# A change to a kernel

A Trainium2 kernel in raw Bass. Each change is traced through the code before it is run; then its result is given, and at the end why.

## The inputs

From the reference program:

~~~python
D_MODEL = 1024
BATCH = 1
SEQ = 256
DEPTH = 1
CTX_LEN = 256
GRID_W = 64
EPS = 1e-6
N_MOD = 6
GDN_HEADS = 8
GDN_HEAD_DIM = 128
GDN_WIDTH = GDN_HEADS * GDN_HEAD_DIM
GDN_CHUNK = 64
CONV_SIZE = 3
GLA_HEADS = 4
GLA_KEY_DIM = D_MODEL // 2
GLA_VALUE_DIM = D_MODEL
GLA_DK = GLA_KEY_DIM // GLA_HEADS
GLA_DV = GLA_VALUE_DIM // GLA_HEADS
GLA_GATE_RANK = 16
GLA_GATE_NORMALIZER = 16.0
GLA_CHUNK = 64
N_EXPERTS = 32
TOP_K = 4
D_EXPERT = D_MODEL
SWIGLU_LIMIT = 7.0
SWIGLU_ALPHA = 1.702
MOE_BLOCK = 128
IN_SPLITS = (GDN_WIDTH, GDN_WIDTH, GDN_WIDTH, GDN_WIDTH, 2 * GDN_HEADS, 2 * GDN_HEADS,
             GLA_KEY_DIM, GLA_KEY_DIM, GLA_VALUE_DIM, GLA_VALUE_DIM, 2 * GLA_GATE_RANK, 2 * D_MODEL)
D_IN = 4 * GDN_WIDTH + 4 * GDN_HEADS + 2 * GLA_KEY_DIM + 2 * GLA_VALUE_DIM + 2 * GLA_GATE_RANK + 2 * D_MODEL
F32 = jnp.float32
_first_inputs = first_inputs
_narrow_inputs = first_inputs
DEPTH_2 = 2
N_META = 16
A_HEAD_DIM = 64
A_W = D_MODEL // 2
IDX_HEADS = 8
def setup_inputs(seed=0):
    out = dict(first_inputs(seed))
    for name, value in second_inputs(seed + 1).items():
        if name != "x":
            out[name + "_2"] = value
    return out
def setup_inputs(seed=0):
    import zlib
    import numpy as np
    out = dict(_drawn_inputs(seed))
    spreads = {}
    factors = {'diff_lambda_2': 4.054}
    for name, (base, spread) in spreads.items():
        noise = np.random.default_rng([zlib.crc32(name.encode()), seed]).standard_normal(out[name].shape)
        drawn = base * np.exp(spread * noise) if base else spread * noise
        out[name] = jnp.asarray(drawn.astype(out[name].dtype))
    for name, factor in factors.items():
        out[name] = (out[name] * factor).astype(out[name].dtype)
    return out
~~~

## The kernel

This version passes the check below. Parts that the changes do not touch are left out, as marked.

~~~python
import contextlib
import math
import concourse.bass as bass
import numpy as np
from concourse import mybir
from concourse.alu_op_type import AluOpType as ALU
F32 = mybir.dt.float32
FR = mybir.dt.float32r
U32 = mybir.dt.uint32
ACT = mybir.ActivationFunctionType
AX = mybir.AxisListType
P = 128
D = 1024
KT = D // P
CTX, LAT = 256, 256
TOK = CTX + LAT
EPS = 1e-6
# ... lines 18 to 24 left out
E_N = 32
TOP = 4
COL_Q, COL_K, COL_V, COL_ZA, COL_BETA, COL_A = 0, 1024, 2048, 3072, 4096, 4112
COL_GQ, COL_GK, COL_GV, COL_RB, COL_LR, COL_GATE = 4128, 4640, 5152, 6176, 7200, 7232
V_C, V_CCTX, V_BMOD, V_MIX, V_FFN, V_FIN = 0, 8, 16, 64, 72, 80
# ... lines 30 to 37 left out
SLOTS = 64
# ... lines 39 to 41 left out
K_STRICT = K_ROT + P
K_IOTA = K_STRICT + P
# ... lines 44 to 89 left out
    lg = np.log1p(-np.exp2(-5.0 - np.arange(4)))
# ... lines 91 to 110 left out
    def wait(self, n=None):
        self.eng.wait_ge(self.sem, self.n if n is None else n)
class Banks:
    def __init__(self, banks):
        self.all = banks
# ... lines 116 to 118 left out
def stage(nc, names, held=()):
# ... lines 120 to 126 left out
            def _(dve):
                for s in every[0::4]:
                    dve.sem_clear(s)
            @block.scalar
            def _(act):
                for s in every[1::4]:
                    act.sem_clear(s)
            @block.tensor
            def _(pe):
                for s in every[2::4]:
                    pe.sem_clear(s)
            @block.sync
            def _(sp):
                for s in every[3::4]:
                    sp.sem_clear(s)
# ... lines 142 to 144 left out
        def _(dve):
            for s in sems[0::4]:
                dve.sem_clear(s)
        @block.scalar
        def _(act):
            for s in sems[1::4]:
                act.sem_clear(s)
        @block.tensor
        def _(pe):
            for s in sems[2::4]:
                pe.sem_clear(s)
        @block.sync
        def _(sp):
            for s in sems[3::4]:
                sp.sem_clear(s)
def rsqrt_stage(nc, tag, ps, src, tiles, n, width, ones, sq, rinv, mean_of, eps=EPS):
# ... lines 161 to 170 left out
        def _(pe):
            for k in range(tiles):
                pe.wait_ge(squared, k + 1)
                ins = pe.matmul(ps[:, :n], ones, sq[:, k, :n], start=(k == 0), stop=(k == tiles - 1))
            ins.then_inc(summed, 1)
        @block.scalar
        def _(act):
            act.wait_ge(var, 1)
            act.activation(rinv, rinv, ACT.Sqrt).then_inc(std, 1)
# ... lines 180 to 185 left out
        self.raw, self.lo, self.hi, self.xs = raw, lo, hi, xs
    @classmethod
    def alloc(cls, ctx, nc, name, n):
        raw, lo = both_types(ctx, nc, f"{name}_raw", [P, KT, 8 * P])
        hi = ctx.enter_context(nc.sbuf_tensor(f"{name}_hi", [P, RING_HI, 8 * P], FR))
# ... lines 191 to 194 left out
    raw, lo, hi, xs = buf.raw, buf.lo, buf.hi, buf.xs
# ... lines 196 to 198 left out
        def _(sp):
            with sp.Fori(0, blocks) as b:
                for k in range(KT):
                    sp.wait_ge(used, b * KT + (k + 1))
                    sp.dma_start(raw[:, k, :cols], wview(b, k)).then_inc(loaded[k], 16)
# ... lines 204 to 263 left out
        def sb(name, shape, c=ctx, dt=F32):
            return c.enter_context(nc.sbuf_tensor(name, shape, dt))
        ps = Banks(ctx.enter_context(nc.psum_tensor("banks", [P, 8, 512], F32)))
        con = sb("con", [P, K_N])
        vec = sb("vec", [P, 8 * P])
        xT, xT_r = both_types(ctx, nc, "xT", [P, KT, LAT])
        modT = sb("modT", [P, 48, 2])
# ... lines 271 to 273 left out
        ident, ones = con[:, K_ID:K_ID + P], con[:, K_ONE:K_ONE + P]
# ... lines 275 to 287 left out
        def sb(name, shape):
            return ctx.enter_context(nc.sbuf_tensor(name, shape, F32))
# ... lines 290 to 292 left out
        sq = sb("sq", [P, KT, TOK])
        rinv = sb("rinv", [P, TOK])
        cs = sb("cs", [P, KT, 2])
        gain = sb("gain", [P, KT, 2])
# ... lines 297 to 316 left out
        bgu = a["b_gu"].rearrange("a e (m p) -> (a e m) p", p=P)
# ... lines 318 to 332 left out
            def _(act):
                for g, r, src in rows:
                    act.dma_start(stg[r:r + src.shape[0], g, :], src).then_inc(rows_in, 16)
                for half in range(2):
                    act.dma_start(stg[20:22, 1, half * 64:half * 64 + 64], a["diff_norm_2"]).then_inc(rows_in, 16)
# ... lines 338 to 367 left out
            def _(sp):
                for g in range(4, 12):
                    sp.wait_ge(summed, g - 3)
                    load_group(sp, g)
                sp.dma_start(wba[:, :, :], a["w_in"][0, :, COL_BETA:COL_BETA + 32].rearrange("(k p) n -> p k n", p=P)).then_inc(wba_in, 16)
            @block.gpsimd
            def _(pool):
                pool.tensor_copy(xT[:, :, :], allT[:, :, CTX:TOK]).then_inc(latent, 1)
# ... lines 376 to 452 left out
def gdn(nc, a, ps, con, vec, hT, yaT, metaT, wba, wba_in, rows_stored, ident, ones):
    w_in = a["w_in"]
    H = GDN_H
    with contextlib.ExitStack() as ctx:
        def sb(name, shape):
            return ctx.enter_context(nc.sbuf_tensor(name, shape, F32))
        def sems(names):
            return [ctx.enter_context(nc.semaphore(f"gdn_{n}")) for n in names.split()]
        H2 = 2 * H
        gcon = sb("gcon", [P, G_N])
        hot = sb("hot2", [32, 2 * T2])
# ... lines 464 to 469 left out
        tmp = sb("tmp_ba", [P, NT, H2])
# ... lines 471 to 495 left out
        X = sb("X", [P, 2, NT, P])
        wT = sb("wT", [P, 2, NT, P])
        vn = sb("vn", [P, 2, NT, P])
        S = sb("S", [P, 2, 3, P])
# ... lines 500 to 562 left out
            def _(pool):
                pool.memset(padl[:, :, :, :], 0.0)
                pool.memset(padc[:, :, :], 0.0).then_inc(zeroed, 1)
# ... lines 566 to 648 left out
            def _(sp):
                for h in range(2, H):
                    for n, used in enumerate((k_mm, v_mm, q_mm, z_mm)):
                        sp.wait_ge(used, h - 1)
                        load(sp, h, n)
# ... lines 654 to 1027 left out
def gla(nc, a, ps, con, vec, hT, ybT, ident, ones):
    w_in = a["w_in"]
# ... lines 1030 to 1032 left out
    with contextlib.ExitStack() as ctx:
        def sb(name, shape):
            return ctx.enter_context(nc.sbuf_tensor(name, shape, F32))
# ... lines 1036 to 1055 left out
        S = sb("lS", [P, 2, DV])
        oT = sb("loT", [P, 2, LAT])
        sq = sb("lsq", [P, 2, LAT])
# ... lines 1059 to 1101 left out
            def _(sp):
                for h in range(GLA_H - 2):
                    sp.wait_ge(rb_mm, 2 * h + 2)
                    load_head(sp, h + 2)
# ... lines 1106 to 1374 left out
def merge(nc, a, ps, hT, yaT, ybT, xT, modT):
    W, RING, HIS = 4 * P, 12, 8
# ... lines 1377 to 1382 left out
    with contextlib.ExitStack() as ctx:
        def sb(name, shape, dt=F32):
            return ctx.enter_context(nc.sbuf_tensor(name, shape, dt))
        raw, rest = zip(*(both_types(ctx, nc, f"mg_raw{u}", [P, W]) for u in range(RING)))
        hi = [sb(f"mg_hi{u}", [P, W], FR) for u in range(HIS)]
# ... lines 1388 to 1392 left out
        with stage(nc, "mg_his mg_los mg_used mg_xhi mg_xlo mg_done mg_taken mg_gated mg_yb " + loads) as \
# ... lines 1394 to 1433 left out
            def _(act):
                def rounded(n):
                    act.wait_ge(loaded[n % RING], n // RING * 16 + 16)
                    if n >= HIS:
                        act.wait_ge(used, n - HIS + 1)
                    act.activation(hi[n % HIS][:, :], raw[n % RING][:, :], ACT.Copy).then_inc(his, 1)
# ... lines 1440 to 1471 left out
                def lo(n):
                    dve.wait_ge(his, n + 1)
                    dve.tensor_tensor(rest[n % RING][:, :], raw[n % RING][:, :], hi[n % HIS][:, :].bitcast(F32), ALU.subtract)\
                       .then_inc(los, 1)
# ... lines 1476 to 1527 left out
    def wait(self):
        self.eng.wait_ge(self.sem, self.item * self.per + self.n)
NEXP = E_N
UNITS, HI_SLOTS, OVER_HI = 12, 6, 4
LIMIT = 7.0
# ... lines 1533 to 1542 left out
def experts(nc, a, ps, con, vec, xT, xT_r, modT, ident, ones):
    RMAX = LAT // SLOTS
    NJ = RMAX * E_N
    order = stream_order()
    place = {unit: n for n, unit in enumerate(order)}
    w_gu, w_down = a["w_gu"][0], a["w_down"][0]
    with contextlib.ExitStack() as ctx:
        def sb(name, shape, dt=F32):
            return ctx.enter_context(nc.sbuf_tensor(name, shape, dt))
        h_hi = sb("htok_hi", [P, 2, D], FR)
        h_lo = sb("htok_lo", [P, 2, D], FR)
        rankr = sb("rankr", [P, 2, RMAX, E_N])
        gate = sb("gate", [P, 2, E_N])
        flags = sb("flags", [1, NJ], mybir.dt.int32)
        items = sb("items", [1, NJ], mybir.dt.int32)
        raw, rest = zip(*(both_types(ctx, nc, f"moe_raw{u}", [P, 16 * P]) for u in range(UNITS)))
        loaded = [ctx.enter_context(nc.semaphore(f"unit_in{u}")) for u in range(UNITS)]
        x_kept = ctx.enter_context(nc.semaphore("x_kept"))
        kept = a["x_kept"].rearrange("p (k t) -> p k t", k=KT)
        def load_unit(sp, n):
            ph, e, q = order[n]
            w = w_down[e, q * 2 * P:(q + 1) * 2 * P, :] if ph == "d" else \
# ... lines 1565 to 1578 stand in the diff
        pickT, gslot = pickTs[0], gslots[0]
        xs_own = sb("moe_xs", [P, 2, KT, 2 * SLOTS], FR)
        xs_lent = xT_r[:, :, :].rearrange("p k t -> p (k t)").rearrange("p (j k n) -> p j k n", j=2, k=KT)
        gs = sb("gu_tok", [P, 2, D])
        g = sb("gu", [P, 2, 4, SLOTS])
        sg = con[:, K_INC:K_INC + 4 * SLOTS].rearrange("p (m n) -> p m n", m=4)
# ... lines 1585 to 1590 stand in the diff
            for k in range(KT):
                for x, c in ((h_hi, 0), (h_lo, SLOTS)):
                    for t in range(2):
                        ins = pe.matmul(ps[bank + k // 4][:, k % 4 * P + c:k % 4 * P + c + SLOTS], x[:, t, k * P:(k + 1) * P],
                                        hot_one[:, t, 0:SLOTS], start=(t == 0), stop=(t == 1))
            return ins
        def gathered(bank):
            return ps.all[:, bank:bank + 2, :].rearrange("p b (k n) -> p (b k) n", k=4)
        def xs_of(e):
            return (xs_lent if e // 2 % 2 == 0 else xs_own)[:, e % 2]
        def hot_at(e):
            return pick[:, e // 2 % 2, :, e % 2, :]
        def slots_of(pe, hot_one, gates, bank):
            for t in range(2):
                pe.transpose(ps[bank][:, t * P:(t + 1) * P], hot_one[:, t, :].bitcast(F32), ident)
            for t in range(2):
                ins = pe.matmul(ps[bank][:, LAT:LAT + 1], hot_one[:, t, :].bitcast(F32), gates(t), start=(t == 0), stop=(t == 1))
            return ins
        def one_hot(dve, hot_one, rank):
            for t in range(2):
                ins = dve.tensor_scalar(hot_one[:, t, :], con[:, K_SLOT:K_SLOT + P], rank(t), None, ALU.is_equal)
            return ins
# ... lines 1613 to 1623 stand in the diff
                        sp.dma_start(xT[:, :, :], kept).then_inc(x_kept, 16)
                    load_unit(sp, n)
            @block.tensor
            def _(pe):
                def unit(ph, e, q, beside=None):
                    n = place[ph, e, q]
                    x = (acs if ph == "d" else xs_of(e))[:, 2 * q:2 * q + 2, :]
                    pe.wait_ge(los, n + 1)
# ... lines 1632 to 1664 left out
                def turn(e, h, i):
# ... lines 1666 to 1670 left out
                    if i == 7:
                        ins.then_inc(turned, 1)
                def scatter(e, beside=None):
                    pe.wait_ge(y_out, e + 1)
                    for i in range(4):
                        t, c = i // 2, i % 2
                        ins = pe.matmul(ps[4 + i][:, :], pickTs[e % 2][:, t * P:(t + 1) * P], y[:, c * 512:(c + 1) * 512],
                                        start=False, stop=(e == NEXP - 1))
                        if i == 3:
                            ins.then_inc(scat, 1)
                        if beside is not None:
                            beside(i)
                def slots_then_fetch(e, i):
                    if i < 4:
# ... lines 1685 to 1695 stand in the diff
                pe.wait_ge(gu_out, 1)
                unit("u", 0, 0)
                unit("u", 0, 1, lambda i: slots_then_fetch(0, i))
                unit("u", 0, 2)
                for i in range(4, 16):
                    fetch(1, i)
                unit("u", 0, 3)
                for e in range(NEXP):
                    nxt, far = e + 1 < NEXP, e + 3 < NEXP
                    if nxt:
                        if e + 2 < NEXP:
                            pe.wait_ge(x_out, e + 2)
                        else:
                            pe.wait_ge(s_out, e + 1)
# ... lines 1710 to 1732 left out
            def _(act):
                def rounded(n):
                    act.wait_ge(loaded[n % UNITS], n // UNITS * 16 + 16)
                    if n >= HI_SLOTS:
                        act.wait_ge(used, n - HI_SLOTS + 1)
                    act.activation(hi[n % HI_SLOTS][:, :], raw[n % UNITS][:, :], ACT.Copy).then_inc(his, 1)
# ... lines 1739 to 1745 left out
                def out(ph, e):
                    act.wait_ge(used, place[ph, e, 3] + 1)
                    act.activation(gs[:, (ph == "u") * 1, :].rearrange("p (b n) -> p b n", b=2),
                                   ps.all[:, pair(e):pair(e) + 2, :], ACT.Copy).then_inc(gu_out, 1)
                def slots_out(e):
                    act.wait_ge(slots, e + 1)
                    act.activation(gslots[e % 2][:, :], ps[pair(e + 1)][:, LAT:LAT + 1], ACT.Copy, scale=1.0 / ALPHA)
                    act.activation(pickTs[e % 2][:, :], ps[pair(e + 1)][:, 0:LAT], ACT.Copy).then_inc(s_out, 1)
                def results(e):
                    act.wait_ge(used, place["d", e, 3] + 1)
                    act.wait_ge(s_out, e + 1)
                    act.activation(y.rearrange("p (b n) -> p b n", b=2), ps.all[:, pair(e):pair(e) + 2, :], ACT.Copy,
                                   scale=gslots[e % 2][:, 0:1]).then_inc(y_out, 1)
# ... lines 1759 to 1768 stand in the diff
                    nxt = e + 1 < NEXP
                    g0, d0, u0 = place.get(("g", e + 1, 0)), place["d", e, 0], place.get(("u", e + 1, 0))
                    if e:
                        results(e - 1)
                    if nxt:
                        rounded(g0)
# ... lines 1775 to 1782 left out
                    rounded(d0 + 1)
                    rounded(d0 + 2)
                    gated(e, 0)
                    rounded(d0 + 3)
                    gated(e, 1)
                    if nxt:
                        out("g", e + 1)
# ... lines 1790 to 1847 stand in the diff
            @block.scalar
            def _(act):
                for t in range(2):
                    act.activation(ytok[:, t, :].rearrange("p (b n) -> p b n", b=2), ps.all[:, 4 + 2 * t:6 + 2 * t, :],
                                   ACT.Copy).then_inc(in_sb, 1)
            @block.tensor
            def _(pe):
                for t in range(2):
                    pe.wait_ge(in_sb, t + 1)
                    for k in range(KT):
                        ins = pe.transpose(ps[k // 2][:, k % 2 * LAT + t * P:k % 2 * LAT + (t + 1) * P],
                                           ytok[:, t, k * P:(k + 1) * P], ident)
                        if t and k % 2:
                            ins.then_inc(mm, 1)
            @block.vector
            def _(dve):
                for b in range(4):
                    dve.wait_ge(mm, b + 1)
                    dve.tensor_copy(yT[:, 2 * b:2 * b + 2, :], ps[b][:, :].rearrange("p (k t) -> p k t", k=2)).then_inc(on_dve, 1)
# ... lines 1867 to 1877 left out
        with stage(nc, over_names + " " + over_loads) as (block, hot, gath, x_out, used, his, los, gu_out, turned, t_free, glu,
# ... lines 1879 to 1940 left out
            def _(dve):
                dve.sem_inc(added, 4)
                def act_first(v, i, e, h):
# ... lines 1944 to 1951 left out
                def act_second(v, i, h):
# ... lines 1953 to 1966 left out
                    def lo(*units):
                        for u in units:
                            dve.wait_ge(his, i * UNITS + (u + 1))
                            dve.tensor_tensor(rest[u][:, :], raw[u][:, :], hi[u % OVER_HI][:, :].bitcast(F32),
                                              ALU.subtract).then_inc(los, 1)
# ... lines 1972 to 1990 left out
            def _(act):
                def body(i, e, j):
                    def rounded(*units):
                        for u in units:
                            act.wait_ge(loads[u], i * 16 + 16)
                            act.wait_ge(used, i * UNITS + (u + 1 + UNITS - OVER_HI))
                            act.activation(hi[u % OVER_HI][:, :], raw[u][:, :], ACT.Copy).then_inc(his, 1)
# ... lines 1998 to 2022 left out
        sq = raw[0][:, :].rearrange("p (k t) -> p k t", k=KT)
        rinv = y[:, 0:LAT]
        with stage(nc, "fin1_res fin1_sq fin1_sum fin1_var fin1_std fin1_inv") as (block, res, squared, summed, var, std, inv):
# ... lines 2026 to 2040 left out
            def _(act):
                act.preload_act_table(ACT.Sqrt)
                for k in range(KT):
                    act.wait_ge(res, k + 1)
                    act.activation(sq[:, k, :], xT[:, k, :], ACT.Square).then_inc(squared, 1)
                act.wait_ge(var, 1)
                act.activation(rinv, rinv, ACT.Sqrt).then_inc(std, 1)
            @block.tensor
            def _(pe):
                for k in range(KT):
# ... lines 2051 to 2206 stand in the diff
IN_BLOCKS = [(QI * P, 4, QI), (0, 4, QA), (4 * P, 4, KA), (8 * P, 4, VA), (COL2_B, 4, QB), (COL2_B + 4 * P, 4, VB),
             (COL2_B + 8 * P, 4, KC), (COL2_B + 12 * P, 2, GC)]
V_TILES = (VA, VA + 1, VA + 2, VA + 3, VB, VB + 1, VC, VC + 1)
IX_STEPS = 8 + 2 + 2 * (TOPK2 // 8) + 2
A_SCALE, B_SCALE, IX_SCALE = 0.125, 32.0 ** -0.5, 512.0 ** -0.5
# ... lines 2212 to 2229 left out
def second(nc, a, ps, con, vec, xT, metaT, rows_stored, ident, ones, out):
# ... lines 2231 to 2236 left out
    GR = [groups2(l) for l in range(DEPTH2)]
# ... lines 2238 to 2246 left out
        for i, (t, br, m0, ms) in enumerate(GR[l]):
# ... lines 2248 to 2254 left out
        for i, (t, br, m0, ms) in enumerate(GR[l]):
# ... lines 2256 to 2259 left out
    def sums_at(l, i):
        t, br, m0, ms = GR[l][i - 1]
# ... lines 2262 to 2275 left out
    with contextlib.ExitStack() as ctx:
        def sb(name, shape, dt=F32, c=ctx):
            return c.enter_context(nc.sbuf_tensor(name, shape, dt))
# ... lines 2279 to 2286 left out
        rinv = sb("rinv2", [P, T2])
        raw, rest = zip(*(both_types(ctx, nc, f"w2_raw{u}", [P, UNIT2]) for u in range(RING2)))
        hi = [sb(f"w2_hi{u}", [P, UNIT2], FR) for u in range(HI2)]
# ... lines 2290 to 2300 left out
        sm = sb("sm2", [P, 6, 8])
# ... lines 2302 to 2322 left out
        sq, fin = big[:, 0:KT, 0:LAT], big[:, KT:2 * KT, 0:LAT]
# ... lines 2324 to 2819 left out
                def lo(key):
                    n, w = at_u[key], width_of(key)
                    dve.wait_ge(his, n + 1)
                    dve.tensor_tensor(rest[n % RING2][:, 0:w], raw[n % RING2][:, 0:w], hi[n % HI2][:, 0:w].bitcast(F32),
                                      ALU.subtract).then_inc(los, 1)
# ... lines 2825 to 3195 left out
def setup(bacc, inputs):
# ... lines 3197 to 3202 left out
    for name, x in given.items():
        x = np.ascontiguousarray(x)
        arrays["in_" + name] = x
        aps[name] = nc.dram_tensor("in_" + name, x.shape, mybir.dt.from_np(x.dtype), kind="ExternalInput").ap()
    aps["x_kept"] = nc.dram_tensor("x_kept", (P, KT * LAT), F32, kind="Internal").ap()
    aps["bias_rows"] = nc.dram_tensor("bias_rows", (P, 12, 2 * T2), F32, kind="Internal").ap()
    return nc, arrays, aps
~~~

## The check

Each version is built for the chip and then run in the instruction-level simulator with its race detector on. The run must end, and the outputs must be finite and agree with the reference within bounds. A version can fail by a data race, a semaphore race, a deadlock, NaN or inf, wrong values, a read of memory that it has not written, or a refusal by the build. The simulator fills memory that was never written with NaN and refuses most reads of bytes that still belong to an earlier tile. The race detector takes semaphore waits and drains, with what follows from them, as order. Queue order serves between TensorE's matmuls and transposes, except in the row-tile case below; on another engine it does not order a compute instruction's write after an earlier compute instruction's read, whatever the distance. It also counts as data races, when nothing orders them, two engines on one PSUM bank and 32-partition quadrant, reads included; two matmuls from different row tiles of one tiling mode into one bank and quadrant; and two Pool instructions in which different Q7 cores both read or both write the same 16 partitions, the cores being counted from each operand's start partition. A wait on an engine's compute instruction covers its earlier compute instructions. Most reads of SBUF or PSUM bytes last written under another tensor's name are refused, padding included.

## Change 1, to the kernel above

~~~diff
--- before.py
+++ after.py
@@ -1565,14 +1565,29 @@
                 w_gu[e, q * 2 * P:(q + 1) * 2 * P, (ph == "u") * D:(ph == "u") * D + D]
             sp.dma_start(raw[n % UNITS][:, :].rearrange("p (k n) -> p k n", k=2),
                          w.rearrange("(k p) n -> p k n", p=P)).then_inc(loaded[n % UNITS], 16)
-        def first_units(sp):
-            sp.dma_start(kept, xT[:, :, :]).then_inc(x_kept, 16)
-            for n in range(UNITS):
-                load_unit(sp, n)
-        route(nc, a, ps, con, vec, xT, modT, ident, ones, h_hi, h_lo, rankr, gate, flags, items, first_units)
-        hi = [sb(f"moe_hi{s}", [P, 16 * P], FR) for s in range(HI_SLOTS - 1)]
+        hi = [sb(f"moe_hi{s}", [P, 16 * P], FR) for s in range(3)]
+        with contextlib.ExitStack() as early:
+            def tmp(name, shape, dt=F32):
+                return early.enter_context(nc.sbuf_tensor(name, shape, dt))
+            inv_rms = tmp("rrinv", [P, LAT])
+            gain = tmp("rgain", [P, KT])
+            wr = tmp("wr", [P, KT, E_N])
+            br = tmp("br", [P, E_N])
+            lg = tmp("lg", [P, 2, E_N])
+            top = tmp("top", [P, 2, 8])
+            idx = tmp("idx", [P, 2, 8], U32)
+            idf = tmp("idf", [P, 2, 8])
+            pr = tmp("pr", [P, 2, TOP])
+            sm = tmp("sm", [P, 2])
+            sel = tmp("sel", [P, 2, E_N])
+            one = tmp("one_hot", [P, TOP, 2, E_N])
+            cnt = tmp("cnt", [1, RMAX, E_N])
+            num = tmp("num", [1, RMAX * E_N])
+            scan = tmp("scan", [1, (RMAX - 1) * E_N])
+        hi += [sb(f"moe_hi{s}", [P, 16 * P], FR) for s in (3, 4)]
         sum_f, last_hi = both_types(ctx, nc, "moe_yT", [P, 16 * P])
         hi.append(last_hi)
+        h2T = sum_f[:, :].rearrange("p (k t) -> p k t", k=KT)
         pick = sb("pick", [P, 2, 2, 2, 2 * SLOTS], FR)
         pickTs = [sb("pickT0", [2 * SLOTS, LAT])[:, :], con[:, K_STRICT:K_STRICT + LAT]]
         gslots = [sb(f"gate_slot{i}", [2 * SLOTS, 1]) for i in range(2)]
@@ -1585,6 +1600,9 @@
         y_sb, acs = both_types(ctx, nc, "y_tok", [P, KT, 2 * SLOTS])
         y = y_sb[:, :, :].rearrange("p k n -> p (k n)")
         gcur = sb("gate_cur", [P, 2])
+        bd, gT = y[0:E_N, :], pickT[0:E_N, :]
+        rsq = gs[:, :, :].rearrange("p t n -> p (t n)").rearrange("p (k t) -> p k t", k=KT)
+        marks = {}
         fold = con[:, K_FOLD:K_FOLD + SLOTS]
         bgu = vec[:, 4 * P:8 * P].rearrange("p (e s m) -> p e s m", s=2, m=KT)
         def gather(pe, hot_one, bank):
@@ -1613,11 +1631,210 @@
         def pair(e):
             return 2 * (e % 2)
         names = ("hot gath x_out his los used gu_out turned t_free glu clip sig prod act_hi act_ready slots s_out y_out "
-                 "scat")
+                 "scat r_w r_bd r_sq r_sum r_var r_std r_h r_logit r_htok r_exp r_rank r_h_act r_h_split r_gt r_v")
         with stage(nc, names, held=[*loaded, x_kept]) as (block, hot, gath, x_out, his, los, used, gu_out, turned, t_free, glu, clip,
-                                               sig, prod, act_hi, act_ready, slots, s_out, y_out, scat):
+                                               sig, prod, act_hi, act_ready, slots, s_out, y_out, scat, wr_in, bd_in, squared,
+                                               norm_sum, var, std, h_ready, logits, h_tok, exps, ranks, h_act, h_split, gate_t, on_dve):
+            def choose(dve, lo, hot_of):
+                v = Count(dve, on_dve)
+                for k in range(KT):
+                    dve.tensor_tensor(rsq[:, k, :], xT[:, k, :], xT[:, k, :], ALU.mult).then_inc(squared, 1)
+                v(dve.tensor_scalar(gain[:, :], modT[:, 4 * KT:5 * KT, 0], 1.0, None, ALU.add))
+                v.wait()
+                v(dve.tensor_tensor(gain[:, :], gain[:, :], vec[:, V_FFN:V_FFN + KT], ALU.mult))
+                dve.wait_ge(norm_sum, 1)
+                dve.tensor_scalar(inv_rms[:, :], ps[0][:, 0:LAT], 1.0 / D, EPS, ALU.mult, ALU.add).then_inc(var, 1)
+                dve.wait_ge(std, 1)
+                v(dve.reciprocal(inv_rms[:, :], inv_rms[:, :]))
+                v.wait()
+                for k in range(KT):
+                    v(dve.scalar_tensor_tensor(h2T[:, k, :], xT[:, k, :], gain[:, k:k + 1], inv_rms[:, :], ALU.mult, ALU.mult))
+                    if k:
+                        v.wait(v.n - 1)
+                        dve.tensor_scalar(h2T[:, k - 1, :], h2T[:, k - 1, :], modT[:, 3 * KT + k - 1, 0:1], None, ALU.add).then_inc(h_ready, 1)
+                v.wait()
+                dve.tensor_scalar(h2T[:, KT - 1, :], h2T[:, KT - 1, :], modT[:, 4 * KT - 1, 0:1], None, ALU.add).then_inc(h_ready, 1)
+                lo(0)
+                dve.wait_ge(logits, 1)
+                v(dve.tensor_tensor(lg[:, :, :], ps.all[:, 1:3, 0:E_N], br[:, :].unsqueeze(1).broadcast_to([P, 2, E_N]), ALU.add))
+                v.wait()
+                for t in range(2):
+                    v(dve.max(top[:, t, :], lg[:, t, :]))
+                v.wait()
+                for t in range(2):
+                    v(dve.max_index(idx[:, t, :], top[:, t, :], lg[:, t, :]))
+                v(dve.tensor_tensor(pr[:, :, :], top[:, :, 0:TOP], top[:, :, 0:1].broadcast_to([P, 2, TOP]), ALU.subtract))
+                marks["pr"] = v.n
+                v.wait()
+                v(dve.tensor_copy(idf[:, :, :], idx[:, :, :]))
+                v.wait()
+                for j in range(TOP):
+                    v(dve.tensor_tensor(one[:, j, :, :], con[:, K_IOTA:K_IOTA + E_N].unsqueeze(1).broadcast_to([P, 2, E_N]),
+                                        idf[:, :, j:j + 1].broadcast_to([P, 2, E_N]), ALU.is_equal))
+                v.wait()
+                v(dve.tensor_tensor(sel[:, :, :], one[:, 0], one[:, 1], ALU.add))
+                for j in (2, 3):
+                    v.wait()
+                    v(dve.tensor_tensor(sel[:, :, :], sel[:, :, :], one[:, j], ALU.add))
+                marks["sel"] = v.n
+                dve.wait_ge(exps, 1)
+                v(dve.reduce_sum(sm[:, :], pr[:, :, :], axis=AX.X))
+                v.wait()
+                v(dve.reciprocal(sm[:, :], sm[:, :]))
+                v.wait()
+                v(dve.tensor_tensor(pr[:, :, :], pr[:, :, :], sm[:, :].unsqueeze(2).broadcast_to([P, 2, TOP]), ALU.mult))
+                v.wait()
+                for j in range(TOP):
+                    v(dve.tensor_tensor(one[:, j, :, :], one[:, j, :, :], pr[:, :, j:j + 1].broadcast_to([P, 2, E_N]), ALU.mult))
+                v.wait()
+                v(dve.tensor_tensor(gate[:, :, :], one[:, 0], one[:, 1], ALU.add))
+                for j in (2, 3):
+                    v.wait()
+                    v(dve.tensor_tensor(gate[:, :, :], gate[:, :, :], one[:, j], ALU.add))
+                marks["gate"] = v.n
+                dve.wait_ge(ranks, 1)
+                v(dve.scalar_tensor_tensor(lg[:, :, :], ps[0][:, 0:2 * E_N].rearrange("p (t e) -> p t e", t=2), 1.0, sel[:, :, :],
+                                           ALU.add, ALU.mult))
+                v.wait()
+                for r in range(RMAX):
+                    v(dve.tensor_scalar(rankr[:, :, r, :], lg[:, :, :], -1.0 - r * SLOTS, None, ALU.add))
+                    if r == 0:
+                        v.wait()
+                        hot_of(0)
+                        hot_of(1)
+                        split(dve, 0)
+                for r in range(RMAX):
+                    v(dve.tensor_scalar(cnt[:, r, :], ps[2][0:1, 2 * E_N:3 * E_N], float(r * SLOTS), None, ALU.is_gt))
+                split(dve, 1)
+                v.wait()
+                more = cnt[:, :, :].rearrange("p r e -> p (r e)")[:, E_N:]
+                v(dve.tensor_copy(flags[:, E_N:], more))
+                v(dve.reduce_sum(num[:, 0:1], more, axis=AX.X))
+                v(dve.tensor_scalar(num[:, E_N:], more, 0.0, 1.0, ALU.mult, ALU.add))
+                v.wait()
+                v(dve.tensor_copy(flags[:, 0:1], num[:, 0:1]))
+                v(dve.tensor_tensor_scan(scan[:, :], num[:, E_N:], more, 0.0, ALU.mult, ALU.add))
+                dve.wait_ge(gate_t, 1)
+                v(dve.tensor_copy(gT, ps[7][0:E_N, 0:LAT]))
+                marks["gT"] = v.n
+                v(dve.tensor_tensor(scan[:, :], scan[:, :], more, ALU.subtract))
+                v.wait()
+                v(dve.tensor_copy(items[:, E_N:], scan[:, :]))
+                marks["end"] = v.n
+            def split(dve, t):
+                dve.wait_ge(h_act, t + 1)
+                dve.tensor_tensor(h_lo[:, t, :].rearrange("p (b n) -> p b n", b=2), ps.all[:, 3 + 2 * t:5 + 2 * t, :],
+                                  h_hi[:, t, :].bitcast(F32).rearrange("p (b n) -> p b n", b=2),
+                                  ALU.subtract).then_inc(h_split, 1)
+            def choose_act(act, rounded):
+                act.preload_act_table(ACT.Sqrt)
+                act.wait_ge(var, 1)
+                act.activation(inv_rms[:, :], inv_rms[:, :], ACT.Sqrt).then_inc(std, 1)
+                act.preload_act_table(ACT.Exp)
+                for n in range(3):
+                    rounded(n)
+                act.wait_ge(on_dve, marks["pr"])
+                act.activation(pr[:, :, :], pr[:, :, :], ACT.Exp).then_inc(exps, 1)
+                for t in range(2):
+                    act.wait_ge(h_tok, t + 1)
+                    act.activation(h_hi[:, t, :].rearrange("p (b n) -> p b n", b=2), ps.all[:, 3 + 2 * t:5 + 2 * t, :],
+                                   ACT.Copy).then_inc(h_act, 1)
+            def choose_pe(pe):
+                for k in range(KT):
+                    pe.wait_ge(squared, k + 1)
+                    ins = pe.matmul(ps[0][:, 0:LAT], ones, rsq[:, k, :], start=(k == 0), stop=(k == KT - 1))
+                ins.then_inc(norm_sum, 1)
+                pe.wait_ge(wr_in, 32)
+                for k in range(KT):
+                    pe.wait_ge(h_ready, k + 1)
+                    for t in range(2):
+                        ins = pe.matmul(ps[1 + t][:, 0:E_N], h2T[:, k, t * P:(t + 1) * P], wr[:, k, :],
+                                        start=(k == 0), stop=(k == KT - 1))
+                ins.then_inc(logits, 1)
+                for t in range(2):
+                    for k in range(KT):
+                        ins = pe.transpose(ps[3 + 2 * t + k // 4][:, k % 4 * P:(k % 4 + 1) * P], h2T[:, k, t * P:(t + 1) * P], ident)
+                    ins.then_inc(h_tok, 1)
+                pe.wait_ge(on_dve, marks["sel"])
+                pe.matmul(ps[0][:, 0:E_N], con[:, K_STRICT:K_STRICT + P], sel[:, 0, :], start=True, stop=True)
+                pe.matmul(ps[0][:, E_N:2 * E_N], con[:, K_STRICT:K_STRICT + P], sel[:, 1, :], start=True, stop=False)
+                pe.matmul(ps[0][:, E_N:2 * E_N], ones, sel[:, 0, :], start=False, stop=True)
+                pe.matmul(ps[2][:, 2 * E_N:3 * E_N], ones, sel[:, 0, :], start=True, stop=False)
+                pe.matmul(ps[2][:, 2 * E_N:3 * E_N], ones, sel[:, 1, :], start=False, stop=True).then_inc(ranks, 1)
+                pe.wait_ge(on_dve, marks["gate"])
+                for t in range(2):
+                    ins = pe.transpose(ps[7][0:E_N, t * P:(t + 1) * P], gate[:, t, :], ident)
+                ins.then_inc(gate_t, 1)
+            def biases(pe):
+                pe.wait_ge(on_dve, marks["gT"])
+                pe.wait_ge(bd_in, 16)
+                for t in range(2):
+                    for c in range(2):
+                        pe.matmul(ps[4 + 2 * t + c][:, :], gT[:, t * P:(t + 1) * P], bd[:, c * 512:(c + 1) * 512],
+                                  start=True, stop=False)
+            @block.vector
+            def _(dve):
+                def lo(*units):
+                    for n in units:
+                        dve.wait_ge(his, n + 1)
+                        dve.tensor_tensor(rest[n % UNITS][:, :], raw[n % UNITS][:, :], hi[n % HI_SLOTS][:, :].bitcast(F32),
+                                          ALU.subtract).then_inc(los, 1)
+                def hot_of(e):
+                    one_hot(dve, hot_at(e), lambda t: rankr[:, t, 0, e:e + 1]).then_inc(hot, 1)
+                def act_first(e, h):
+                    dve.wait_ge(turned, 2 * e + h + 1)
+                    if e or h:
+                        dve.wait_ge(act_ready, 2 * e + h)
+                    dve.tensor_tensor(g[:, :, :, :], ps[pair(e) + h][:, :].rearrange("p (s m n) -> p s m n", s=2, m=4),
+                                      bgu[:, e, :, 4 * h:4 * h + 4].unsqueeze(3).broadcast_to([P, 2, 4, SLOTS]),
+                                      ALU.add).then_inc(t_free, 1)
+                    dve.wait_ge(t_free, 2 * e + h + 1)
+                    dve.tensor_scalar(g[:, 0], g[:, 0], LIMIT, None, ALU.min).then_inc(glu, 1)
+                    dve.tensor_scalar(g[:, 1], g[:, 1], LIMIT, -LIMIT, ALU.min, ALU.max).then_inc(clip, 1)
+                def act_second(e, h):
+                    dve.wait_ge(sig, 2 * e + h + 1)
+                    dve.wait_ge(clip, 2 * e + h + 1)
+                    dve.scalar_tensor_tensor(g[:, 0], g[:, 1], 1.0, sg[:, :, :], ALU.add, ALU.mult).then_inc(prod, 1)
+                    dve.wait_ge(prod, 2 * e + h + 1)
+                    dve.tensor_copy(acs[:, 4 * h:4 * h + 4, 0:SLOTS], g[:, 0]).then_inc(act_hi, 1)
+                    dve.wait_ge(act_hi, 2 * e + h + 1)
+                    dve.tensor_tensor(acs[:, 4 * h:4 * h + 4, SLOTS:], g[:, 0],
+                                      acs[:, 4 * h:4 * h + 4, 0:SLOTS].bitcast(F32), ALU.subtract).then_inc(act_ready, 1)
+                choose(dve, lo, hot_of)
+                hot_of(2)
+                hot_of(3)
+                lo(*range(1, 8))
+                for e in range(NEXP):
+                    nxt = e + 1 < NEXP
+                    g0, d0, u0 = place.get(("g", e + 1, 0)), place["d", e, 0], place.get(("u", e + 1, 0))
+                    if nxt:
+                        lo(g0)
+                        if e % 2 and e + 4 < NEXP:
+                            dve.wait_ge(slots, e + 1)
+                            hot_of(e + 3)
+                            hot_of(e + 4)
+                        lo(g0 + 1, g0 + 2, g0 + 3)
+                    lo(d0)
+                    act_first(e, 0)
+                    lo(d0 + 1)
+                    act_second(e, 0)
+                    act_first(e, 1)
+                    lo(d0 + 2)
+                    act_second(e, 1)
+                    lo(d0 + 3)
+                    if nxt:
+                        lo(u0, u0 + 1, u0 + 2, u0 + 3)
+                dve.wait_ge(x_kept, 32)
             @block.sync
             def _(sp):
+                sp.dma_start(wr[:, :, :], a["w_router"][0].rearrange("(k p) n -> p k n", p=P)).then_inc(wr_in, 16)
+                sp.dma_start(br[:, :], a["b_router"].broadcast_to([P, E_N])).then_inc(wr_in, 16)
+                for n in range(3):
+                    load_unit(sp, n)
+                sp.dma_start(bd, a["b_down"][0]).then_inc(bd_in, 16)
+                sp.dma_start(kept, xT[:, :, :]).then_inc(x_kept, 16)
+                for n in range(3, UNITS):
+                    load_unit(sp, n)
                 for n in range(UNITS, len(order)):
                     sp.wait_ge(used, n - UNITS + 1)
                     if n - UNITS == place["u", NEXP - 3, 3]:
@@ -1685,11 +1902,14 @@
                         slots_in(e, i)
                     elif e + 2 < NEXP:
                         fetch(e + 1, i - 4)
+                choose_pe(pe)
                 pe.wait_ge(hot, 2)
                 for r in range(2):
+                    pe.wait_ge((h_act, h_split)[r], 2)
                     for i in range(16):
                         ins = fetch_part(r, 2 * r, i)
                 ins.then_inc(gath, 1)
+                biases(pe)
                 pe.wait_ge(x_out, 1)
                 for q in range(4):
                     unit("g", 0, q)
@@ -1759,10 +1979,12 @@
                 def gated(e, h):
                     act.wait_ge(glu, 2 * e + h + 1)
                     act.activation(sg[:, :, :], g[:, 0], ACT.Silu, scale=ALPHA).then_inc(sig, 1)
+                choose_act(act, rounded)
                 act.preload_act_table(ACT.Silu)
                 act.wait_ge(x_kept, 16)
                 x_of(0, (0, 0), (1, 2))
-                for n in range(8):
+                act.wait_ge(on_dve, marks["end"])
+                for n in range(3, 8):
                     rounded(n)
                 out("g", 0)
                 for e in range(NEXP):
@@ -1790,58 +2012,6 @@
                         for q in range(4):
                             rounded(u0 + q)
                 results(NEXP - 1)
-            @block.vector
-            def _(dve):
-                def lo(*units):
-                    for n in units:
-                        dve.wait_ge(his, n + 1)
-                        dve.tensor_tensor(rest[n % UNITS][:, :], raw[n % UNITS][:, :], hi[n % HI_SLOTS][:, :].bitcast(F32),
-                                          ALU.subtract).then_inc(los, 1)
-                def hot_of(e):
-                    one_hot(dve, hot_at(e), lambda t: rankr[:, t, 0, e:e + 1]).then_inc(hot, 1)
-                def act_first(e, h):
-                    dve.wait_ge(turned, 2 * e + h + 1)
-                    if e or h:
-                        dve.wait_ge(act_ready, 2 * e + h)
-                    dve.tensor_tensor(g[:, :, :, :], ps[pair(e) + h][:, :].rearrange("p (s m n) -> p s m n", s=2, m=4),
-                                      bgu[:, e, :, 4 * h:4 * h + 4].unsqueeze(3).broadcast_to([P, 2, 4, SLOTS]),
-                                      ALU.add).then_inc(t_free, 1)
-                    dve.wait_ge(t_free, 2 * e + h + 1)
-                    dve.tensor_scalar(g[:, 0], g[:, 0], LIMIT, None, ALU.min).then_inc(glu, 1)
-                    dve.tensor_scalar(g[:, 1], g[:, 1], LIMIT, -LIMIT, ALU.min, ALU.max).then_inc(clip, 1)
-                def act_second(e, h):
-                    dve.wait_ge(sig, 2 * e + h + 1)
-                    dve.wait_ge(clip, 2 * e + h + 1)
-                    dve.scalar_tensor_tensor(g[:, 0], g[:, 1], 1.0, sg[:, :, :], ALU.add, ALU.mult).then_inc(prod, 1)
-                    dve.wait_ge(prod, 2 * e + h + 1)
-                    dve.tensor_copy(acs[:, 4 * h:4 * h + 4, 0:SLOTS], g[:, 0]).then_inc(act_hi, 1)
-                    dve.wait_ge(act_hi, 2 * e + h + 1)
-                    dve.tensor_tensor(acs[:, 4 * h:4 * h + 4, SLOTS:], g[:, 0],
-                                      acs[:, 4 * h:4 * h + 4, 0:SLOTS].bitcast(F32), ALU.subtract).then_inc(act_ready, 1)
-                for e in range(4):
-                    hot_of(e)
-                lo(*range(8))
-                for e in range(NEXP):
-                    nxt = e + 1 < NEXP
-                    g0, d0, u0 = place.get(("g", e + 1, 0)), place["d", e, 0], place.get(("u", e + 1, 0))
-                    if nxt:
-                        lo(g0)
-                        if e % 2 and e + 4 < NEXP:
-                            dve.wait_ge(slots, e + 1)
-                            hot_of(e + 3)
-                            hot_of(e + 4)
-                        lo(g0 + 1, g0 + 2, g0 + 3)
-                    lo(d0)
-                    act_first(e, 0)
-                    lo(d0 + 1)
-                    act_second(e, 0)
-                    act_first(e, 1)
-                    lo(d0 + 2)
-                    act_second(e, 1)
-                    lo(d0 + 3)
-                    if nxt:
-                        lo(u0, u0 + 1, u0 + 2, u0 + 3)
-                dve.wait_ge(x_kept, 32)
         yT = sum_f[:, :].rearrange("p (k t) -> p k t", k=KT)
         ytok = raw[0][:, :].rearrange("p (t n) -> p t n", t=2)
         with stage(nc, "yt_sb yt_mm yt_v") as (block, in_sb, mm, on_dve):
@@ -2051,156 +2221,6 @@
                     pe.wait_ge(squared, k + 1)
                     ins = pe.matmul(ps[0][:, 0:LAT], ones, sq[:, k, :], start=(k == 0), stop=(k == KT - 1))
                 ins.then_inc(summed, 1)
-def route(nc, a, ps, con, vec, xT, modT, ident, ones, h_hi, h_lo, rankr, gate, flags, items, first_units):
-    RMAX = LAT // SLOTS
-    with contextlib.ExitStack() as ctx:
-        def sb(name, shape, dt=F32):
-            return ctx.enter_context(nc.sbuf_tensor(name, shape, dt))
-        h2T = sb("h2T", [P, KT, LAT])
-        sq = sb("rsq", [P, KT, LAT])
-        rinv = sb("rrinv", [P, LAT])
-        gain = sb("rgain", [P, KT])
-        wr = sb("wr", [P, KT, E_N])
-        br = sb("br", [P, E_N])
-        bd = sb("bd", [E_N, D])
-        lg = sb("lg", [P, 2, E_N])
-        top = sb("top", [P, 2, 8])
-        idx = sb("idx", [P, 2, 8], U32)
-        idf = sb("idf", [P, 2, 8])
-        pr = sb("pr", [P, 2, TOP])
-        sm = sb("sm", [P, 2])
-        sel = sb("sel", [P, 2, E_N])
-        one = sb("one_hot", [P, TOP, 2, E_N])
-        cnt = sb("cnt", [1, RMAX, E_N])
-        num = sb("num", [1, RMAX * E_N])
-        scan = sb("scan", [1, (RMAX - 1) * E_N])
-        gT = sb("gT", [E_N, LAT])
-        rsqrt_stage(nc, "ffn", ps[0], lambda k: xT[:, k, :], KT, LAT, LAT, ones, sq, rinv[:, :], D)
-        with stage(nc, "r_w r_v r_mm r_act r_h_act r_split") as (block, w_in, on_dve, mm, on_act, h_act, h_split):
-            @block.sync
-            def _(sp):
-                sp.dma_start(wr[:, :, :], a["w_router"][0].rearrange("(k p) n -> p k n", p=P)).then_inc(w_in, 16)
-                sp.dma_start(br[:, :], a["b_router"].broadcast_to([P, E_N])).then_inc(w_in, 16)
-                sp.dma_start(bd[:, :], a["b_down"][0]).then_inc(w_in, 16)
-                first_units(sp)
-            @block.vector
-            def _(dve):
-                v = Count(dve, on_dve)
-                v(dve.tensor_scalar(gain[:, :], modT[:, 4 * KT:5 * KT, 0], 1.0, None, ALU.add))
-                v.wait()
-                v(dve.tensor_tensor(gain[:, :], gain[:, :], vec[:, V_FFN:V_FFN + KT], ALU.mult))
-                for k in range(KT):
-                    v(dve.tensor_tensor(h2T[:, k, :], xT[:, k, :], rinv[:, :], ALU.mult))
-                v.wait()
-                for k in range(KT):
-                    v(dve.tensor_scalar(h2T[:, k, :], h2T[:, k, :], gain[:, k:k + 1], modT[:, 3 * KT + k, 0:1], ALU.mult, ALU.add))
-                dve.wait_ge(mm, 1)
-                dve.wait_ge(w_in, 48)
-                v(dve.tensor_tensor(lg[:, :, :], ps[0][:, 0:2 * E_N].rearrange("p (t e) -> p t e", t=2),
-                                    br[:, :].unsqueeze(1).broadcast_to([P, 2, E_N]), ALU.add))
-                v.wait()
-                for t in range(2):
-                    v(dve.max(top[:, t, :], lg[:, t, :]))
-                v.wait()
-                for t in range(2):
-                    v(dve.max_index(idx[:, t, :], top[:, t, :], lg[:, t, :]))
-                v(dve.tensor_tensor(pr[:, :, :], top[:, :, 0:TOP], top[:, :, 0:1].broadcast_to([P, 2, TOP]), ALU.subtract))
-                v.wait()
-                v(dve.tensor_copy(idf[:, :, :], idx[:, :, :]))
-                v.wait()
-                for j in range(TOP):
-                    v(dve.tensor_tensor(one[:, j, :, :], con[:, K_IOTA:K_IOTA + E_N].unsqueeze(1).broadcast_to([P, 2, E_N]),
-                                        idf[:, :, j:j + 1].broadcast_to([P, 2, E_N]), ALU.is_equal))
-                v.wait()
-                v(dve.tensor_tensor(sel[:, :, :], one[:, 0], one[:, 1], ALU.add))
-                for j in (2, 3):
-                    v.wait()
-                    v(dve.tensor_tensor(sel[:, :, :], sel[:, :, :], one[:, j], ALU.add))
-                sel_at = v.n
-                assert sel_at == SEL_AT
-                dve.wait_ge(on_act, 1)
-                v(dve.reduce_sum(sm[:, :], pr[:, :, :], axis=AX.X))
-                v.wait()
-                v(dve.reciprocal(sm[:, :], sm[:, :]))
-                v.wait()
-                v(dve.tensor_tensor(pr[:, :, :], pr[:, :, :], sm[:, :].unsqueeze(2).broadcast_to([P, 2, TOP]), ALU.mult))
-                v.wait()
-                for j in range(TOP):
-                    v(dve.tensor_tensor(one[:, j, :, :], one[:, j, :, :], pr[:, :, j:j + 1].broadcast_to([P, 2, E_N]), ALU.mult))
-                v.wait()
-                v(dve.tensor_tensor(gate[:, :, :], one[:, 0], one[:, 1], ALU.add))
-                for j in (2, 3):
-                    v.wait()
-                    v(dve.tensor_tensor(gate[:, :, :], gate[:, :, :], one[:, j], ALU.add))
-                assert v.n == GATE_AT
-                dve.wait_ge(mm, 2)
-                v(dve.scalar_tensor_tensor(lg[:, :, :], ps[1][:, 0:2 * E_N].rearrange("p (t e) -> p t e", t=2), 1.0, sel[:, :, :],
-                                           ALU.add, ALU.mult))
-                v.wait()
-                for r in range(RMAX):
-                    dve.tensor_scalar(rankr[:, :, r, :], lg[:, :, :], -1.0 - r * SLOTS, None, ALU.add)
-                    v(dve.tensor_scalar(cnt[:, r, :], ps[2][0:1, 0:E_N], float(r * SLOTS), None, ALU.is_gt))
-                v.wait()
-                more = cnt[:, :, :].rearrange("p r e -> p (r e)")[:, E_N:]
-                v(dve.tensor_copy(flags[:, E_N:], more))
-                v(dve.reduce_sum(num[:, 0:1], more, axis=AX.X))
-                v(dve.tensor_scalar(num[:, E_N:], more, 0.0, 1.0, ALU.mult, ALU.add))
-                v.wait()
-                v(dve.tensor_copy(flags[:, 0:1], num[:, 0:1]))
-                v(dve.tensor_tensor_scan(scan[:, :], num[:, E_N:], more, 0.0, ALU.mult, ALU.add))
-                v.wait()
-                v(dve.tensor_tensor(scan[:, :], scan[:, :], more, ALU.subtract))
-                v.wait()
-                v(dve.tensor_copy(items[:, E_N:], scan[:, :]))
-                dve.wait_ge(mm, 5)
-                v(dve.tensor_copy(gT[:, :], ps[7][0:E_N, 0:LAT]))
-                assert v.n == GT_AT
-                for t in range(2):
-                    dve.wait_ge(h_act, t + 1)
-                    dve.tensor_tensor(h_lo[:, t, :].rearrange("p (b n) -> p b n", b=2), ps.all[:, 3 + 2 * t:5 + 2 * t, :],
-                                      h_hi[:, t, :].bitcast(F32).rearrange("p (b n) -> p b n", b=2),
-                                      ALU.subtract).then_inc(h_split, 1)
-            @block.scalar
-            def _(act):
-                act.wait_ge(on_dve, PR_AT)
-                act.activation(pr[:, :, :], pr[:, :, :], ACT.Exp).then_inc(on_act, 1)
-                for t in range(2):
-                    act.wait_ge(mm, 3 + t)
-                    act.activation(h_hi[:, t, :].rearrange("p (b n) -> p b n", b=2), ps.all[:, 3 + 2 * t:5 + 2 * t, :],
-                                   ACT.Copy).then_inc(h_act, 1)
-            @block.tensor
-            def _(pe):
-                pe.wait_ge(on_dve, 18)
-                pe.wait_ge(w_in, 48)
-                for t in range(2):
-                    for k in range(KT):
-                        ins = pe.matmul(ps[0][:, t * E_N:(t + 1) * E_N], h2T[:, k, t * P:(t + 1) * P], wr[:, k, :],
-                                        start=(k == 0), stop=(k == KT - 1))
-                ins.then_inc(mm, 1)
-                pe.wait_ge(on_dve, SEL_AT)
-                pe.matmul(ps[1][:, 0:E_N], con[:, K_STRICT:K_STRICT + P], sel[:, 0, :], start=True, stop=True)
-                pe.matmul(ps[1][:, E_N:2 * E_N], con[:, K_STRICT:K_STRICT + P], sel[:, 1, :], start=True, stop=False)
-                pe.matmul(ps[1][:, E_N:2 * E_N], ones, sel[:, 0, :], start=False, stop=True)
-                pe.matmul(ps[2][:, 0:E_N], ones, sel[:, 0, :], start=True, stop=False)
-                pe.matmul(ps[2][:, 0:E_N], ones, sel[:, 1, :], start=False, stop=True).then_inc(mm, 1)
-                for t in range(2):
-                    for k in range(KT):
-                        ins = pe.transpose(ps[3 + 2 * t + k // 4][:, k % 4 * P:(k % 4 + 1) * P], h2T[:, k, t * P:(t + 1) * P], ident)
-                    ins.then_inc(mm, 1)
-                pe.wait_ge(on_dve, GATE_AT)
-                for t in range(2):
-                    ins = pe.transpose(ps[7][0:E_N, t * P:(t + 1) * P], gate[:, t, :], ident)
-                ins.then_inc(mm, 1)
-                pe.wait_ge(on_dve, GT_AT)
-                pe.wait_ge(h_split, 2)
-                for t in range(2):
-                    for c in range(2):
-                        pe.matmul(ps[4 + 2 * t + c][:, :], gT[:, t * P:(t + 1) * P], bd[:, c * 512:(c + 1) * 512],
-                                  start=True, stop=False)
-PR_AT = 24
-SEL_AT = PR_AT + 1 + TOP + 3
-GATE_AT = SEL_AT + 3 + TOP + 3
-GT_AT = GATE_AT + 1 + LAT // SLOTS + 8
 DEPTH2 = 2
 UNIT2, RING2, HI2 = 4 * P, 12, 8
 QA, KA, VA, QI, QB, KB, VB, QC, KC, VC, GC = 0, 4, 8, 12, 16, 18, 20, 22, 24, 26, 28
~~~

### Trace

1. Hunks in order.
- Allocation: `hi` splits into 3 + 2 buffers. The `early` tensors are opened and closed between them, and `h2T` becomes a view of `sum_f`.
- Views: `bd` on `y[0:E_N]`, `gT` on `pickT[0:E_N]`, `rsq` on `gs`, plus the `marks` dictionary.
- Stage: 15 new semaphores, `choose`, `split`, `choose_act`, `choose_pe`, `biases`. The vector block moves in front of sync. Sync now issues wr, br, units 0–2, bd, kept, units 3–11.
- Tensor: `choose_pe` first, new waits on `(h_act, h_split)[r]`, then `biases`.
- Scalar: `choose_act`, then a wait on `marks["end"]` before `rounded(3..7)`.
- The old vector block and all of `route` with its constants go.

2. Names against the unpacking. `r_w r_bd r_sq r_sum r_var r_std r_h r_logit r_htok r_exp r_rank r_h_act r_h_split r_gt r_v` meets `wr_in … gate_t, on_dve`: 15 each, in matching order. `marks` is filled by the vector body, which now comes textually before the scalar and tensor bodies that read it.

3. Space. Per partition, `early` takes 1024+32+1024+128+256+64+64+64+32+8+256+1024+512+512+384 = 5384 bytes. `hi[3]`, which follows on the freed bytes, takes 8192, so the final total does not grow. Can `hi[3]` be written while an early tensor is live? `rounded(3)` follows `act.wait_ge(on_dve, marks["end"])`. Before that mark DVE waited for `ranks` and `logits`, which cover PE's reads of `sel` and `wr`. The same mark protects `h2T` under `hi[5]`, whose last PE reads precede `h_tok` 2.

4. Norm. DVE writes eight `rsq` slices. PE waits `squared` k+1 and sums into bank 0. DVE writes `inv_rms` and raises `var`, ACT takes the root and raises `std`, and DVE inverts at count 3 and waits. In the `h2T` loop, k=0 gives count 4. At k=1 the count is 5, and `v.wait(v.n - 1)` waits for 4 before the add on slice 0. At k=7 the count is 11, and a full wait precedes the last add. `h_ready` reaches 8.

5. Logits. PE waits `wr_in` 32, the full total of its two DMAs. The two token halves accumulate in separate banks 1 and 2, so neither `start` clears the other's bits. DVE reads both after `logits`; `br` is ordered through PE's wait.

6. Selection counts: lg 12, max 14, max_index 16, pr 17, idf 18, one 22, sel 25. Each dependent step has `v.wait()` before it. ACT's Exp waits for 17, and DVE's sum waits for `exps`. Then sm 26 and 27, pr 28, one 32, gate 35, all with waits.

7. PSUM in the middle. Rank matmuls write banks 0 and 2 after `marks["sel"]`, so DVE's earlier reads there are finished. `cnt` reads bank 2 in counts 41–44. Could the lo-half gather (`fetch_part(1, 2, i)`) overwrite banks 2 and 3 during those reads? PE waits `h_split` 2, and `split(dve, 1)` is issued after the `cnt` loop; a wait on an engine's compute instruction covers its earlier compute instructions. The hi-half writes banks 0 and 1 after `hot` 2, past the lg reads. The body of `fetch_part` is left out; the reading of r as hi or lo rests on the layout of `pick`, with t ahead of e%2.

8. Banks 4–7. ACT's `h_hi` copies precede `h_act`, DVE's subtractions precede `h_split` 2, and the bank 7 copy carries `marks["gT"]`. `biases` waits for that mark and `bd_in` 16 before its four `start=True` matmuls. That ordering is complete.

9. Deadlock. `lo(0)` needs `his` 1, which ACT raises after `std` and the load of unit 0. `split` needs `h_act`, which needs `exps` and `h_tok`, both earlier. `rounded(6)` needs `used` 1, from PE's first unit, which needs `los` 1 and `x_out` 1. ACT waits for `end` only after `x_of`, and DVE reaches `end` needing only `gate_t`, raised before PE's gather. No cycle appears.

10. The tail of `choose`, against the removed `route`. Previously: `tensor_tensor_scan(scan…)`, then `v.wait()`, then `tensor_tensor(scan, scan, more, subtract)`, then `v.wait()`, then `items`. Now the order is:
- `v.wait()` at 47; flags copy 48; `v(dve.tensor_tensor_scan(scan[:, :], …))` 49;
- `dve.wait_ge(gate_t, 1)`;
- `v(dve.tensor_copy(gT, ps[7][0:E_N, 0:LAT]))` 50;
- `v(dve.tensor_tensor(scan[:, :], scan[:, :], more, ALU.subtract))` 51;
- `v.wait()`, items 52.

The subtraction reads and rewrites the 96 floats that instruction 49 writes. The last `on_dve` wait before it is for 47.

11. Does `gate_t` supply the order? PE raises it after `pe.wait_ge(on_dve, marks["gate"])`, that is 35, so it says nothing about 49. No other wait stands between 49 and 51.

12. Does the intervening gT copy supply it? The Trainium skill's VectorE page says that a same-engine read after a write is not made safe by the drain. It adds that one intervening DVE op removed the staleness in its measurement. The check, however, takes waits and drains as order and, between compute instructions, grants queue order only to TensorE's matmuls and transposes, except in the row-tile case. The kernel's own practice points the same way: `act_second` waits on `clip`, DVE's own semaphore, although `lo` runs between, and step 4 waits across an intervening instruction. Both the read and the overwrite of `scan` are therefore unordered against the scan.

13. Remaining places. `acs` overwrites `bd` after `turned`, behind `biases` on PE. `xT_r` is written after `x_kept` 16, with the body of `x_of` left out. `rsq` under `gs` is next written by `out`, after `used`.

14. Weighing. The buffer reuse, banks and counts hold. The one gap is the dropped wait between counts 49 and 51 on `scan`, present on every schedule because nothing in the code depends on timing there. The values would probably still come out right, so the forecast is a report from the race detector. The doubt is whether it accepts the one instruction in between.

Verdict before the run: it fails with a data race (chance of passing: 17 in 100).

### Result

The version failed with a data race.

~~~text
RaceCondition: Single-core race (core 0)
READ(scan) without proper synchronization with prior op WRITE(scan) which is DVE instruction #1200, but this READ is only synchronized with DVE instructions through #1198.
Prior Instruction I-9590 : DVE TensorScalarPtr out=[dt.float32@scan_set:[[96, 1], [1, 96]]] in=[dt.float32@num_set+32:[[128, 1], [1, 96]], 0, dt.float32@cnt_set+32:[[128, 1], [1, 96]]] op0=AluOpType.mult reverse0=False op1=AluOpType.add reverse1=False apply_transpose=False is_tensor_scalar_addr=False is_scalar_tensor_tensor=True is_tensor_tensor_scan=True negate_second_output=False  update:S[r_v]++1
Current Instruction I-9593 : DVE TensorTensor out=[dt.float32@scan_set:[[96, 1], [1, 96]]] in=[dt.float32@scan_set:[[96, 1], [1, 96]], dt.float32@cnt_set+32:[[128, 1], [1, 96]]] op=AluOpType.subtract  update:S[r_v]++1
~~~

## Trying a fix

Steps 10 to 12 found this fault. DVE instruction #1200, the TensorScalarPtr that writes `scan`, is count 49; the TensorTensor that reads it is count 51. The `v.wait()` at 47 reaches only #1198. A wait for `on_dve` is needed directly before the subtraction.

~~~diff
--- before.py
+++ after.py
@@ -1718,4 +1718,5 @@
                 v(dve.tensor_copy(gT, ps[7][0:E_N, 0:LAT]))
                 marks["gT"] = v.n
+                v.wait()
                 v(dve.tensor_tensor(scan[:, :], scan[:, :], more, ALU.subtract))
                 v.wait()
~~~

The new wait is for count 50, which covers the scan at 49 before count 51 reads and overwrites it. A wait adds no increment, so `marks["gT"]` stays 50 and `marks["end"]` stays 52. It waits only on earlier DVE instructions and cannot close a cycle. No space changes. The remaining risk is a later fault that the first report hid, in `x_of` or `fetch_part`, whose bodies are partly left out, or in the reused buffers. Chance of passing: 88 in 100.

The patched version passed the check.

The run confirms that this one wait was the missing order, and that nothing the first report hid fails the check; the patched version was not run on a chip. The patch cures the fault and leaves the change whole. It waits for count 50 where 49 would do, so the subtraction also waits for the gT copy, which it does not need. The bodies of `x_of` and `fetch_part` are left out whole, not partly as written before the run. The printed lines show no second place to mend.

## Why change 1 failed

The deciding rule is the check's: waits and drains make order, and between compute instructions queue order serves only TensorE's matmuls and transposes, except in the row-tile case. So the gT copy, an instruction and not a wait, orders nothing for the pair. The removed `route` had a `v.wait()` directly between scan and subtraction.

A chip is not settled. The Trainium skill's VectorE page finds same-engine read-after-write stale without a semaphore, yet measured that one intervening DVE op removed it. Such an op, the gT copy, stands here.

The trace in hindsight. Steps 10 to 12 decided it and hold.

Step 9 is false in "needing only `gate_t`": on the way to `end` DVE also waits for `norm_sum`, `std`, `his` 1, `logits`, `exps`, `ranks` and `h_act` 1 and 2. None of these needs `end`, so the absence of a cycle stands.

Step 7 rests on the left-out `fetch_part`, and step 13 on the left-out `x_of`. The result settles step 14's doubt: one instruction in between is not accepted as order. The patched version, which differs by that one wait, also bears out for this check what the trace concluded on banks, buffer reuse and deadlock.

To carry over. When a chain on an engine other than TensorE is reordered so that a self-wait is lost, find what count each remaining wait covers for every write that is read or overwritten next. Of the engine's own writes, a wait on another engine covers only those that were waited for before that engine's signal, directly or through a third engine.
